# A change to a kernel

A Trainium2 kernel in raw Bass. Each change is traced through the code before it is run; then its result is given, and at the end why.

## The inputs

From the reference program:

~~~python
D_MODEL = 1024
BATCH = 1
SEQ = 512
DEPTH = 2
DEC_BATCH = 8
DEC_SEQ = 1
PAST_LEN = 2048
PAGE_SIZE = 128
N_A_LAYERS = DEPTH // 2
N_B_LAYERS = DEPTH - N_A_LAYERS
GROUP_CH = 16
N_GROUPS = D_MODEL // GROUP_CH
STATE_P = 64
DT_MIN = 0.001
DT_MAX = 0.1
N_HEADS = 16
HEAD_NOPE = 64
HEAD_ROPE = 32
HEAD_V = 64
KV_RANK = 256
Q_RANK = 384
ROPE_BASE = 10000.0
Q_BLOCK = 128
D_FF = 2816
FFN_RES = 0.5
EPS = 1e-6
NEG_BIG = -1e30
kernel_name = "yoco_s5_mla_macaron_step"
~~~

The reference program's inputs, by name, type and shape:

~~~text
x_prompt: float32 [1, 512, 1024]
x_sample: float32 [8, 1, 1024]
state_s5_re: float32 [1, 8, 64, 64]
state_s5_im: float32 [1, 8, 64, 64]
cache_ckv: float32 [160, 128, 256]
cache_kpe: float32 [160, 128, 32]
page_table: int32 [8, 16]
ffn_norm: float32 [2, 2, 1024]
ffn_w_gate: float32 [2, 2, 1024, 2816]
ffn_w_up: float32 [2, 2, 1024, 2816]
ffn_w_down: float32 [2, 2, 2816, 1024]
mix_norm: float32 [2, 1024]
s5_a_re: float32 [1, 64, 64]
s5_a_im: float32 [1, 64, 64]
s5_log_dt: float32 [1, 64]
s5_b_re: float32 [1, 64, 64, 16]
s5_b_im: float32 [1, 64, 64, 16]
s5_c_re: float32 [1, 64, 16, 64]
s5_c_im: float32 [1, 64, 16, 64]
s5_d: float32 [1, 1024]
s5_w_glu_v: float32 [1, 1024, 1024]
s5_w_glu_g: float32 [1, 1024, 1024]
mla_w_dq: float32 [1, 1024, 384]
mla_q_norm: float32 [1, 384]
mla_w_uq: float32 [1, 384, 16, 96]
mla_qn_norm: float32 [1, 64]
mla_qr_norm: float32 [1, 32]
mla_w_o: float32 [1, 1024, 1024]
kv_in_norm: float32 [1024]
kv_w_dkv: float32 [1024, 288]
kv_c_norm: float32 [256]
kv_kpe_norm: float32 [32]
kv_w_uk: float32 [256, 16, 64]
kv_w_uv: float32 [256, 16, 64]
~~~

## The kernel

This version passes the check below. Parts that the changes do not touch are left out, as marked.

~~~python
import math
from contextlib import ExitStack
import numpy as np
import concourse.bass as bass
from concourse import mybir
F32 = mybir.dt.float32
F32R = mybir.dt.float32r
I32 = mybir.dt.int32
BF16 = mybir.dt.bfloat16
ALU = mybir.AluOpType
ACT = mybir.ActivationFunctionType
AX = mybir.AxisListType
P = 128
D = 1024
KD = D // P
SEQ = 512
NB = 8
TOK = SEQ + NB
QTR = TOK // 4
HALF = TOK // 2
FF = 2816
NF = FF // P
HF = NF // 2
# ... lines 24 to 26 left out
NS = 64
L = 8
# ... lines 29 to 31 left out
QP = 4
NPAIR = NG // 2
NH = 16
DN = 64
DR = 32
DQ = DN + DR
DV = 64
R = 256
RT = R // P
QR = 384
QT = QR // P
PAST = 2048
PAGE = 128
NPG = PAST // PAGE
NPOOL = 160
SLOT = PAST // P
SUBS = PAGE // SLOT
SCALE = float(DQ) ** -0.5
# ... lines 50 to 55 stand in the diff
G_KV, G_Q, G_C, G_D, G_QN, G_QR, G_KPE, G_ROWS = 48, 56, 59, 61, 69, 70, 71, 72
C_ID, C_MASK, C_ROT, C_BD = 0, 128, 256, 384
C_COS, C_SIN = 512, 512 + TOK
# ... lines 59 to 61 left out
C_INR = C_IND + HP + 2 * (NH // 2 - 1)
C_S32 = C_INR + HP + 4 * (NH // 4 - 1)
# ... lines 64 to 67 left out
S_STEPS = (3, 2, 1, 0)
T_STEPS = ((0, (0,)), (512, (1,)), (896, (2, 3)))
Q_POS = (0, 2, 1, 3)
# ... lines 71 to 74 left out
NQT = 3 * NH // 4
Q_ORDER = [NH // 2 + g for g in range(NH // 4)] + list(range(NH // 2))
NSS = len(S_STEPS)
# ... lines 78 to 115 left out
class Slots:
# ... lines 117 to 120 left out
    def add(self, name, nk, dmas=1):
# ... lines 122 to 124 left out
    def arrived(self, n):
        return 16 * sum(self.dmas[m] for m in range(n % 2, n + 1, 2))
# ... lines 127 to 172 left out
        self.before = [max((m for m in range(n) if self.buf[m] == self.buf[n]), default=None) for n in range(self.n)]
# ... lines 174 to 190 left out
        self.eng, self.sem, self.n = eng, sem, 0
# ... lines 192 to 195 left out
def yoco_step(nc, inp, out):
    slots = plan()
# ... lines 198 to 202 left out
    with ctx:
        def take(scope, *tensors):
            return [scope.enter_context(nc.sbuf_tensor(*t)) for t in tensors]
        def sem(name):
            return ctx.enter_context(nc.semaphore(name))
# ... lines 208 to 211 left out
        x, sq, ta, tb, cst, gain, cT, kpT, ones, epsc, epsw, sd, rstd, rstc, rbc = take(
# ... lines 213 to 218 left out
        raw = take(ctx, *[(f"raw{j}", [P, HF * P], F32) for j in range(2)])
# ... lines 220 to 223 left out
        be0, lst, pt, slot_row = take(ctx, ("be0", [P, KD, P], F32), ("lst", [P, 3, 4, NPAIR], F32), ("pt", [P, NB], I32), ("slot_row", [P, NB], I32))
# ... lines 225 to 246 left out
        with ExitStack() as s:
            with ExitStack() as m:
                wsh, = take(m, ("wsh", [P, NG, 2 * NS], F32))
            tsh, yr2, stmp, mu = take(
                s, ("tsh", [P, NG, L, GC], F32), ("yr2", [P, 2, SEQ], F32), ("stmp", [P, 2, 512], F32), ("mu", [P, NBK, 4, NPAIR], F32))
        with ExitStack() as s:
            kpad, ckf, kpf, kw, cko, cks = take(s, ("kpad", [P, 18, TOK], F32), ("ckf", [P, RT, TOK], F32),
# ... lines 254 to 261 stand in the diff
                with ExitStack() as a:
                    cqf, _, cqh, cql, qsq, uk, ukT = take(
                        a, ("cqf", [P, QT, TOK], F32), ("after_cq", [P, 4 * SEQ - QT * TOK], F32), ("cqh", [P, QT, TOK], F32R), ("cql", [P, QT, TOK], F32R),
                        ("qsq", [P, 2, TOK], F32), ("uk", [P, RT, NH * DN], F32), ("ukT", [P, NH // 2, RT, P], F32))
                with ExitStack() as a:
                    qs, kk, vv, pp, pT, maskb, identb, mx, nm, sm, rs = take(
# ... lines 268 to 270 left out
            with ExitStack() as m:
                w4h, w4l = take(m, ("w4h", [P, 2, KD * P], F32R), ("w4l", [P, 2, KD * P], F32R))
            with ExitStack() as m:
# ... lines 274 to 280 stand in the diff
                kb2 = be0[:, :, :].rearrange("p k m -> p (k m)")[:, 0:NPG * DR].rearrange("p (g e) -> p g e", g=NPG)
                cb, kb = [cb0, cb1, cb2], [kb0, kb1, kb2]
        ps = ctx.enter_context(nc.psum_tensor("ps", [P, 8, 512], F32))
# ... lines 284 to 295 left out
        nwt, wsel = (tb[:, i, 0:NB * HP].rearrange("p (b h) -> p b h", b=NB) for i in range(2))
# ... lines 297 to 334 left out
        row_rstd = rbc[:, 3 * P:3 * P + NCH]
        same, own_step = row_tmp[:, 0, 0:GC], row_tmp[:, 1, KD * GC:KD * GC + L]
# ... lines 337 to 343 stand in the diff
        cosT, sinT = cst[:, C_COS:C_COS + TOK], cst[:, C_SIN:C_SIN + TOK]
        w_in = [sem("w_in0"), sem("w_in1")]
        w_hi, w_lo, w_used = sem("w_hi"), sem("w_lo"), sem("w_used")
        x_in = [sem(f"x_in{j}") for j in range(5)]
        c_in, g_in, p_in, g_zero, filled = sem("c_in"), sem("g_in"), sem("p_in"), sem("g_zero"), sem("filled")
        id_in, gf_in, x_free = sem("ident_in"), sem("ffn_gain_in"), sem("x_free")
        g_tr, g_rdy, x_tr, x_upd, sq_rdy, ss_done = (sem(n) for n in ("g_tr", "g_rdy", "x_tr", "x_upd", "sq_rdy", "ss_done"))
        std_rdy, rstd_rdy, rb_rdy = sem("std_rdy"), sem("rstd_rdy"), sem("rb_rdy")
        xn_rdy, xh_rdy, xl_rdy = sem("xn_rdy"), sem("xh_rdy"), sem("xl_rdy")
        f_sig, f_g, f_u, f_t, f_h, f_hi, f_lo, g_sig = (sem(n) for n in ("f_sig", "f_g", "f_u", "f_t", "f_h", "f_hi", "f_lo", "g_sig"))
        m_zero, d_o2, t_in = sem("mla_zero"), sem("dec_o_head"), sem("trig_in")
        dch, ach, gch = sem("dch"), sem("ach"), sem("gch")
        pa, pd = sem("par_act"), sem("par_dve")
        s_in, s_s0, s_tr, s_u, s_z, s_w, s_e, s_ls, s_bb, s_bp, s_ctc, s_sb = (sem("s5_" + n) for n in (
            "in", "state_in", "tr", "u", "param_sb", "prepared", "param_ps", "lam_cols", "bb", "bp", "c_powers", "copied"))
        s_wb, s_x, s_xe, s_sc, s_sn, s_tp, s_ct, s_yp, s_ysp, s_y1 = (sem("s5_" + n) for n in (
            "wb", "x", "x_sb", "scan", "sample", "taps_used", "ct", "y_ps", "ys_ps", "y"))
        s_kd, s_y3, s_q5, s_q6, s_q7, s_fp, s_fe, s_fo = (sem("s5_" + n) for n in (
            "taps_d", "y_copied", "ys_out", "ys_hi", "ys_lo", "fin_ps", "fin", "fin_out"))
        k_ev, k_n, k_rot, k_rdy, k_ch, k_cl, k_op, k_oe, k_out = (sem("kv_" + n) for n in (
            "copied", "norm", "rot", "rdy", "hi", "lo", "out_ps", "out_sb", "out"))
        q_c, q_p, q_ev, q_ss, q_sd, q_rs, q_rb, q_ro, q_rot, q_rdy = (sem("q_" + n) for n in (
            "down", "tile", "copied", "ss", "std", "roots", "rb", "roped", "rot", "rdy"))
        l_in, l_tr, l_ev, l_q, l_qe, l_pe, l_s, l_rdy = (sem("lat_" + n) for n in (
            "in", "tr", "ev", "q", "q_sb", "qpe", "snew", "rdy"))
        a_k, a_ke, a_v, a_ve, a_mk, a_s, a_m, a_e, a_p, a_t, a_te, a_to, a_o, a_oh, a_ol, a_kp = (sem("att_" + n) for n in (
# ... lines 370 to 379 stand in the diff
        RW_0, RWSH_0, RTAP_0, RTSH_0, RNEW_0, US_0 = 16, 16, 48, [48, 64], 240, 2
        y_tr, y_sb, y_out = sem("y_tr"), sem("y_sb"), sem("y_out")
# ... lines 382 to 398 left out
        GAIN = {"ffn00": G_FFN[0][0], "s5": G_MIX[0], "ffn01": G_FFN[0][1], "kv": G_KV, "ffn10": G_FFN[1][0],
# ... lines 400 to 405 left out
        DQ0, UQ0, PR0, WO0 = at["dq"], at["uq"], at["quad"], at["wo"]
        def halves(ap):
            return ap.rearrange("p (h t) -> p h t", h=2)
        def banks(b, rows=P):
# ... lines 410 to 419 left out
        def raw_of(name, n):
# ... lines 421 to 433 left out
            k0, m0 = {0: (0, 0), 3: (4, 0), 4: (0, 1), 6: (4, 1)}[j]
# ... lines 435 to 469 left out
        def query_cols(par):
            def part(first, width, at_):
                def of_(buf, as_read=False):
                    rows = buf[par][:, 0:QT * 4 * DQ].rearrange("p (k m) -> p k m", k=QT)
# ... lines 474 to 477 left out
            def rotary(b):
                def of_(buf, as_read=False):
                    rows = buf[par][:, 0:QT * 4 * DQ].rearrange("p (k m) -> p k m", k=QT)
# ... lines 481 to 492 left out
        def chunk_scan(own, tt, tmp, hi, done, evacuated, beside=None):
# ... lines 494 to 547 left out
        def _(sp):
# ... lines 549 to 588 left out
            def load_seven(name, i):
# ... lines 590 to 596 left out
                if kind[0] == "pair":
                    cols = slice(2 * kind[1] * P, 2 * (kind[1] + 1) * P)
# ... lines 599 to 679 left out
            def load_quad(q):
                n, par = PR0 + q, (PR0 + q) % 2
                sp.wait_ge(w_lo, n - 1)
                for o, src in ((0, ukd), (2 * RT, uvd)):
                    sp.dma_start(raw[par][:, o * P:(o + 2 * RT) * P].rearrange("p (t m) -> p t m", t=RT),
                                 src[:, :, 2 * q * P:2 * (q + 1) * P]).then_inc(w_in[par], 16)
# ... lines 686 to 688 left out
            def nope_rows(i):
                for h in range(2):
                    sp.dma_start(qs[0:DN, 2 * (i % 2) + h, :], qq[DN * h:DN * h + DN, i, 0:SEQ]).then_inc(a_qs[i % 2], 16)
            def rope_rows(i):
                sp.wait_ge(q_rdy, i // 2 + 1)
# ... lines 694 to 699 stand in the diff
            for j in range(4):
                sp.dma_start(kk[DN:DQ, j, :], kpT[DN:DQ, 0:SEQ]).then_inc(a_kp, 16)
# ... lines 702 to 704 left out
            for i in range(2, NH // 2):
                if i % 2 == 0 and i // 2 + 1 < NH // 4:
                    load_quad(i // 2 + 1)
                elif i % 2 == 0:
                    load(WO0, WO0 % 2, wo[:, :, 0:P], KD)
# ... lines 710 to 715 stand in the diff
            for d in range(2, KD - 2):
                load(WO0 + d, (WO0 + d) % 2, wo[:, :, d * P:d * P + P], KD)
            sp.wait_ge(d_ol, 1)
            load_seven("ffn11", 0)
            for d in range(KD - 2, KD):
                load(WO0 + d, (WO0 + d) % 2, wo[:, :, d * P:d * P + P], KD)
            loads_seven("ffn11", 1)
            for d0, d1 in ((0, 4), (4, 6), (6, 7), (7, 8)):
                sp.wait_ge(y_sb, d1)
                sp.wait_ge(y_sa, YA_0 + d1)
                cols = slice(d0 * P, d1 * P)
                sp.dma_start(out[0][0].rearrange("(t p) d -> p t d", p=P)[:, :, cols], yo[:, :, cols]).then_inc(y_out, 16)
                if d1 in (4, 7):
                    cols = slice(0 if d1 == 4 else 4 * P, d1 * P)
# ... lines 730 to 736 left out
        def _(act):
# ... lines 738 to 963 left out
            def rows_out(d):
                if d >= 2:
                    act.wait_ge(r_out[d % 2], R_0[d % 2] + 16 * (d // 2))
                own(run(ta[:, d % 2, 0:SEQ].rearrange("p (i m b) -> p i m b", i=L, m=NBK),
                        x[:, d, 0:SEQ].rearrange("p (b m i) -> p i m b", m=NBK, i=L), ACT.Copy,
                        scale=gain[:, GAIN["s5"] + d:GAIN["s5"] + d + 1]))
# ... lines 970 to 1005 left out
            for h in range(2):
                rows = slice(NS * h, NS * h + NS)
# ... lines 1008 to 1014 left out
            def gelu(s):
# ... lines 1016 to 1020 left out
                rows = turned_y[s % 2].rearrange("p (j q h c) -> p h q j c", j=L, q=QP, h=2)
# ... lines 1022 to 1122 left out
            act.wait_ge(q_ss, NQT)
            act.wait_ge(filled, 4)
            run(sd[:, 0:2 * P].rearrange("p (b t) -> p b t", b=2), ps[:, 4:6, 0:P], ACT.Sqrt, bias=epsc[:, 1:2])
            run(rstd[DEC, 0:2 * NB].rearrange("p (b t) -> p b t", b=2), ps[DEC, 4:6, P:P + NB], ACT.Sqrt, bias=epsc[DEC, 1:2]).then_inc(q_sd, 1)
# ... lines 1127 to 1133 left out
            keys(1)
            run(identb[:, :], ident, ACT.Copy)
# ... lines 1136 to 1148 stand in the diff
                if i >= 2:
                    act.wait_ge(a_t, 6 * (i - 1))
                for h in range(2):
                    last = run(prob(i, h, t), ps[:, 2 * (n % 2) + h, 0:P * (t + 1)], ACT.Exp,
                               bias=nm[:, i % 2, t, h:h + 1], scale=root_p[:, t, 2 * i + h:2 * i + h + 1], accum_out=sm[:, i % 2, t, h:h + 1])
                last.then_inc(a_e, 1)
# ... lines 1155 to 1162 left out
            def weighted(i):
                act.wait_ge(a_o, i + 1)
# ... lines 1165 to 1179 stand in the diff
                    his(PR0 + i // 2 + 2)
                if more:
# ... lines 1182 to 1185 left out
                if more:
                    softmax(i + 1, 1)
                if i + 2 < NH // 2:
                    keys(i + 2)
                probs(i, 2)
# ... lines 1191 to 1208 stand in the diff
                        run(w4h[:, j, :], raw[(WO0 + j) % 2][:, 0:KD * P], ACT.Copy).then_inc(w_hi, 1)
# ... lines 1210 to 1219 stand in the diff
            run(mrow[:, :, :], mrow[:, :, :], ACT.Exp, scale=SCALE)
            run(nrow[:, :], nrow[:, :], ACT.Exp, scale=SCALE).then_inc(d_we, 1)
            act.wait_ge(d_l, 1)
            run(lat_rows, ps[:, 5, :].rearrange("p (g l) -> p g l", g=NB // NQ), ACT.Copy).then_inc(d_le, 1)
            act.wait_ge(d_of, 1)
            run(xh[:, :, SEQ:TOK], of[:, :, :], ACT.Copy).then_inc(d_oh, 1)
            for d in range(KD):
                if d < 2:
                    n = WO0 + 4 + d
                    act.wait_ge(w_in[n % 2], slots.arrived(n))
                    act.wait_ge(w_used, WO0 + d + 1)
                    run(wh[n % 2][:, 0:KD * P], raw[n % 2][:, 0:KD * P], ACT.Copy).then_inc(w_hi, 1)
# ... lines 1232 to 1235 left out
                elif d == KD - 1:
                    high_freed("ffn11", "wo")
                    act.wait_ge(x_upd, UPD["wo"] + KD)
# ... lines 1239 to 1242 left out
        def _(dve):
            own = Chain(dve, dch)
            V = nc.vector
            tt, stt, ts, copy = V.tensor_tensor, V.scalar_tensor_tensor, V.tensor_scalar, V.tensor_copy
# ... lines 1247 to 1745 left out
            def values(q, part):
# ... lines 1747 to 1753 left out
                copy(vv[:, q % 2, 2 * part:2 * part + 2, :], ps[:, bank, :].rearrange("p (t m) -> p t m", t=2)).then_inc(a_ve, 1)
            dve.wait_ge(q_rb, DEC_RB)
            q_new = qq[:, :, SEQ:TOK]
            tt(q_new, q_new, ps[:, 6, 0:NQT * NB].rearrange("p (i b) -> p i b", b=NB), ALU.mult).then_inc(q_ro, 1)
# ... lines 1758 to 1760 left out
            ts(sd[:, 0:P], ps[:, 7, 0:P], SCALE, None, ALU.mult)
            own(ts(sd[:, P:2 * P], ps[:, 7, 0:P], -SCALE, None, ALU.mult))
            scaled(1)
            dve.wait_ge(m_zero, 1)
# ... lines 1765 to 1771 stand in the diff
            scaled(3)
            los(PR0 + 1)
            values(0, 1)
            def maximum(i, n):
                t = S_STEPS[n]
                step = i * NSS + n
# ... lines 1778 to 1790 left out
            def probs(i, f):
# ... lines 1792 to 1797 left out
                copy(pT[:, h, c:c + w], ps[:, 4 + f % 2, 0:w]).then_inc(a_to, 1)
            def weighted(i):
                dve.wait_ge(a_oh, i + 1)
                tt(xl[:, i, 0:SEQ], ps[:, 6, :], xh[:, i, 0:SEQ], ALU.subtract).then_inc(a_ol, 1)
            maximum(0, 0)
            for n in range(1, NSS):
# ... lines 1804 to 1818 stand in the diff
                    los(PR0 + (i + 1) // 2 + (2 if i > 1 else 1))
                if i >= 1:
                    weighted(i - 1)
                probs(i, 1)
                if more:
# ... lines 1824 to 1826 left out
                probs(i, 3)
                if more:
# ... lines 1829 to 1836 stand in the diff
                if 2 <= i < NH // 2 - 2:
# ... lines 1838 to 1874 stand in the diff
            tt(mrow[:, :, :], mrow[:, :, :], grow1[:, :].unsqueeze(1).to_broadcast([NB, NQ, HP]), ALU.subtract).then_inc(d_w, 1)
            dve.wait_ge(d_we, 1)
            own(tt(lrow[:, :, :], lrow[:, :, :], mrow[:, :, :], ALU.mult))
            own(V.tensor_reduce(trow[:, :], lrow[:, :, :].rearrange("p q h -> p h q"), AX.X, ALU.add))
            own(tt(trow[:, :], trow[:, :], nrow[:, :], ALU.add))
            own(V.reciprocal(grow1[:, :], trow[:, :]))
            own(tt(nrow[:, :], nrow[:, :], grow1[:, :], ALU.mult))
            tt(mrow[:, :, :], mrow[:, :, :], grow1[:, :].unsqueeze(1).to_broadcast([NB, NQ, HP]), ALU.mult)
            tt(own_w[:, :, :], nrow[:, :].unsqueeze(1).to_broadcast([NB, NB, HP]), eye, ALU.mult).then_inc(d_ws, 1)
# ... lines 1884 to 1890 stand in the diff
            dve.wait_ge(d_fin, 1)
            for r in range(RT):
                own(tt(new, nwt[:, :, 0:NH], cT[:, r, SEQ:TOK].unsqueeze(2).to_broadcast([P, NB, NH]), ALU.mult))
                last = tt(olat[:, r, :, :], new, ps[:, 5 + r, 0:NB * HP].rearrange("p (b h) -> p b h", b=NB)[:, :, 0:NH], ALU.add)
                if r < RT - 1:
                    own(last)
            last.then_inc(d_fin, 1)
# ... lines 1898 to 1904 stand in the diff
            for d in range(KD):
                if d < 2:
                    los(WO0 + d + 4)
                elif 4 <= d < KD - 2:
                    los(WO0 + d + 2)
                elif d == KD - 2:
                    seven_lo("ffn11", 0)
                elif d == KD - 1:
                    dve.wait_ge(x_upd, UPD["wo"] + d)
                    for k in range(KD - 1):
# ... lines 1915 to 1922 stand in the diff
            low("ffn11", KD - 1, GEN["ffn11"] + KD - 1)
            seven("ffn11")
        @block.tensor
        def _(pe):
            mm = nc.tensor.matmul
# ... lines 1928 to 1944 left out
            X = (xh, xl, 0)
            def turn(dst, src, rows=P):
                return nc.tensor.transpose(dst, src, ident[0:rows, 0:rows])
# ... lines 1948 to 1984 left out
            def dense(name, n, bank, k, src, first, last):
                h_, l_ = src
                cols = slice(k * P, k * P + P)
# ... lines 1988 to 1993 left out
            def seven(name):
# ... lines 1995 to 2006 left out
                def seventh(p, j, mat, bank, first):
                    n = sv.start[p] + j
                    for k in range(4):
                        cols = slice((4 * mat + k) * P, (4 * mat + k + 1) * P)
# ... lines 2011 to 2401 left out
            def query(i):
# ... lines 2403 to 2408 left out
                for k in range(QT):
                    if i == 0:
                        pe.wait_ge(xl_rdy, XQ + k + 1)
                    for o, (w, srcs) in enumerate(((wh, (cqh, cql)), (wl, (cqh,)))):
                        cols = w[n % 2][:, k * 4 * DQ + m * P:k * 4 * DQ + m * P + P]
# ... lines 2414 to 2472 left out
            def values(q, part):
# ... lines 2474 to 2480 left out
                for t in range(2):
                    rows = slice((2 * part + t) * P, (2 * part + t + 1) * P)
# ... lines 2483 to 2558 left out
            def latent_queries():
                pe.wait_ge(q_ro, DEC_Q)
                for r in range(RT):
                    for i in range(NH // 2):
                        c = (r * (NH // 2) + i) * NB
                        for h in range(2):
                            got = mm(ps[:, 6 + h, c:c + NB], ukT[DN * h:DN * h + DN, i, r, :], qq[DN * h:DN * h + DN, i, SEQ:TOK],
                                     start=True, stop=True, skip_group_check=True)
                got.then_inc(l_q, 1)
            def new_scores():
# ... lines 2569 to 2576 stand in the diff
            decode_roots()
            spread_roots(0)
            pe.wait_ge(q_rs, ROOT_ROWS)
            turn(ps[:, 7, 0:P], rstc[:, 0:P]).then_inc(q_rot, 1)
# ... lines 2581 to 2587 left out
            new_scores()
            for n in range(NSS):
# ... lines 2590 to 2610 stand in the diff
                    scores(i + 1, 0)
                if i >= 1:
                    weighted(i - 1)
                turned_probs(i, 0)
                if more:
# ... lines 2616 to 2619 left out
                if more:
                    scores(i + 1, 2)
                turned_probs(i, 2)
# ... lines 2623 to 2670 stand in the diff
                if b >= 1:
                    pe.wait_ge(d_pe, b)
# ... lines 2673 to 2700 stand in the diff
            for g in range(NB // NQ):
                for c in range(NQ):
                    got = mm(ps[HP * c:HP * c + HP, 5, g * R:g * R + R], wsel[:, NQ * g + c, :], ob[:, NQ * g + c, :],
                             start=True, stop=True, skip_group_check=True)
            got.then_inc(d_l, 1)
            wo_half(2, 0, 5, KD)
            pe.wait_ge(d_le, 1)
            for r in range(RT):
                for g in range(NB // NQ):
                    got = turn(ps[:, 5 + r, g * P:g * P + P], lat_rows[:, g, r * P:r * P + P])
            got.then_inc(d_l, 1)
            wo_half(3, 0, 0, 4)
            pe.wait_ge(d_fin, 2)
# ... lines 2714 to 2720 stand in the diff
            pe.wait_ge(d_ol, 1)
            for d in range(KD):
                if d < 4:
                    wo_half(d, 1, 0, KD)
                else:
                    pe.wait_ge(x_upd, UPD["wo"] + d - 1)
                    product(WO0 + d, (WO0 + d) % 2, KD, X, 2 * (d % 2), free=d == KD - 1)
# ... lines 2728 to 2731 left out
        def _(pool):
            own = Chain(pool, gch)
            G = nc.gpsimd
            G.memset(grow[:, :], 0.0).then_inc(g_zero, 1)
            G.memset(ones[:, :], 1.0).then_inc(filled, 1)
            G.memset(epsc[:, 0:1], EPS).then_inc(filled, 1)
            pool.wait_ge(g_zero, 1)
            rows = [(0, 32, inp["ffn_norm"].rearrange("l s (k p) -> (l s k) p", p=P)),
# ... lines 2740 to 2788 left out
            for r in range(2):
                for h in range(2):
                    rows = slice(NS * h, NS * h + NS)
# ... lines 2792 to 2858 left out
            pool.wait_ge(k_oe, 1)
            pool.dma_start(out[6][0].rearrange("(t p) r -> p t r", p=P), cko[:, :, 0:R]).then_inc(k_out, 16)
            pool.dma_start(out[7][0].rearrange("(t p) r -> p t r", p=P), cko[:, :, R:R + DR]).then_inc(k_out, 16)
# ... lines 2862 to 2869 stand in the diff
            def rows_of(b):
                return bass.IndirectOffsetOnAxis(ap=slot_row[:, b:b + 1], axis=0)
# ... lines 2872 to 2878 stand in the diff
                j = b % 3
                if b == 0:
# ... lines 2881 to 2884 left out
                elif b == 2:
                    pool.wait_ge(a_ol, NH // 2)
                else:
                    pool.wait_ge(d_o, b - 2)
                pool.indirect_dma_start(cb[j][:, :, :].rearrange("p s r -> p (s r)"), None,
                                        inp["cache_ckv"].rearrange("n (u s) r -> (n u) (s r)", s=SLOT), rows_of(b)).then_inc(d_in[j], 16)
# ... lines 2891 to 2905 left out
def kernel(**inputs):
# ... lines 2907 to 2911 left out
    inp = {name: nc.dram_tensor(name, a.shape, mybir.dt.from_np(a.dtype), kind="ExternalInput").ap()
# ... lines 2913 to 2917 left out
~~~

## The check

Each version is built for the chip and then run in the instruction-level simulator with its race detector on. The run must end, and the outputs must be finite and agree with the reference within bounds. A version can fail by a data race, a semaphore race, a deadlock, NaN or inf, wrong values, a read of memory that it has not written, or a refusal by the build. The simulator fills memory that was never written with NaN and refuses most reads of bytes that still belong to an earlier tile.

## Change 1, to the kernel above

~~~diff
--- before.py
+++ after.py
@@ -50,6 +50,10 @@
 HP = 32
 NQ = P // HP
 KB = PAST // NQ
+NJ = R // DR + 1
+PAIRS = tuple((2 * k, 2 * k + 1) for k in range(R // DR // 2)) + ((NJ - 1,),)
+NT = len(PAIRS)
+WO_BANK = ((7, 4), (1, 0), (2, 5), (3, 6))
 NEG = -1e30
 G_FFN = [[0, 8], [16, 24]]
 G_MIX = [32, 40]
@@ -254,8 +258,8 @@
                                                 ("kpf", [P, TOK], F32), ("kw", [P, RT + 1, TOK], F32),
                                                 ("cko", [P, 4, R + DR], F32), ("cks", [NB, R + DR], F32))
         with ExitStack() as s:
-            qlat, qpe, snew = take(s, ("qlat", [P, RT, NB, HP], F32), ("qpe", [P, NB, 4, HP], F32),
-                                   ("snew", [NB, NB, HP], F32))
+            qlat, qrep, snew = take(s, ("qlat", [P, RT, NB, NH], F32), ("qrep", [P, NJ, NB * NH + NH], F32),
+                                    ("snew", [NB, NB, HP], F32))
             with ExitStack() as m:
                 qq, chh, chl, _ = take(m, ("qq", [P, NQT, TOK], F32), ("chh", [P, RT, TOK], F32R),
                                        ("chl", [P, RT, TOK], F32R), ("after_ch", [P, AFTER_CH], F32))
@@ -274,7 +278,7 @@
                 cb0, kb0, cb1, kb1 = take(m, ("cb0", [P, NPG, R], F32), ("kb0", [P, NPG, DR], F32),
                                           ("cb1", [P, NPG, R], F32), ("kb1", [P, NPG, DR], F32))
                 cbT, cb2, mb, nmb, lb, ob, mrow, lrow, grow1, nrow, trow, own_s, own_w = take(
-                    m, ("cbT", [P, RT, PAST], F32), ("cb2", [P, NPG, R], F32), ("mb", [P, NB], F32), ("nmb", [P, NB], F32),
+                    m, ("cbT", [P, NJ - 1, KB], F32), ("cb2", [P, NPG, R], F32), ("mb", [P, NB], F32), ("nmb", [P, NB], F32),
                     ("lb", [P, NB], F32), ("ob", [P, NB, R], F32),
                     ("mrow", [NB, NQ, HP], F32), ("lrow", [NB, NQ, HP], F32), ("grow1", [NB, HP], F32),
                     ("nrow", [NB, HP], F32), ("trow", [NB, HP], F32), ("own_s", [NB, HP], F32), ("own_w", [NB, NB, HP], F32))
@@ -337,7 +341,7 @@
         uv = cb[2][:, :, :].rearrange("p g r -> p (g r)")[:, 0:RT * NH * DV].rearrange("p (t m) -> p t m", t=RT)
         pb = ta[:, 0, 0:KB]
         pbT = ta[:, 1, 0:NQ * P].rearrange("p (m q) -> p m q", m=NQ)
-        kbT = tb[:, 0, 0:4 * P].rearrange("p (g k) -> p g k", g=4)
+        kbT = tb[:, 0, 0:KB]
         of = sq[:, 0, 0:NH // 2 * NB].rearrange("p (i b) -> p i b", b=NB)
         olat = sq[:, 1, 0:RT * NB * NH].rearrange("p (r b h) -> p r b h", r=RT, b=NB)
         ident = cst[:, C_ID:C_ID + P]
@@ -370,10 +374,10 @@
             "k", "k_sb", "v", "v_sb", "mask", "s", "max", "exp", "p", "tr", "tr_a", "tr_d", "o", "oh", "ol", "kpe"))
         a_qs = [sem("att_qs0"), sem("att_qs1")]
         d_in, d_kin = [sem(f"dec_in{j}") for j in range(3)], [sem(f"pool_in{j}") for j in range(3)]
-        d_uv, d_pt, d_t, d_ta, d_td, d_s, d_m, d_e, d_pt2, d_pe, d_o, d_oe, d_rt, d_w, d_we, d_ws, d_wp, d_l, d_fin, d_of, d_oh, d_ol = (
-            sem("dec_" + n) for n in ("uv", "pt", "tr", "tr_a", "tr_d", "s", "max", "exp", "p_tr", "p_sb", "o", "o_sb", "rows",
+        d_uv, d_pt, d_t, d_s, d_m, d_e, d_pt2, d_pe, d_o, d_oe, d_rt, d_w, d_we, d_ws, d_wp, d_l, d_fin, d_of, d_oh, d_ol = (
+            sem("dec_" + n) for n in ("uv", "pt", "tr", "s", "max", "exp", "p_tr", "p_sb", "o", "o_sb", "rows",
                                       "logw", "w", "w_norm", "w_ps", "lat_ps", "fin", "of", "oh", "ol"))
-        d_le = sem("dec_lat_rows")
+        d_le, d_q = sem("dec_lat_rows"), sem("dec_q_rows")
         r_in, RI_0 = [sem("s5_rows_in0"), sem("s5_rows_in1"), x_in[3], x_in[4]], [0, 0, 16, 16]
         r_out, R_0 = [s_in, p_in], [64, 48]
         r_w, r_wsh, r_tap, r_tsh, r_new, s_us = x_in[2], gf_in, c_in, [x_in[4], c_in], g_in, g_tr
@@ -694,6 +698,12 @@
                 for h in range(2):
                     r0 = DN * h + DR * (i % 2)
                     sp.dma_start(qs[DN:DQ, 2 * (i % 2) + h, :], qq[r0:r0 + DR, NH // 2 + i // 2, 0:SEQ]).then_inc(a_qs[i % 2], 16)
+            def latent_rows(i):
+                if i == 0:
+                    sp.wait_ge(l_qe, 1)
+                for q in range(NQ):
+                    sp.dma_start(qrep[DR * i:DR * i + DR, q:NJ - 1:NQ, 0:NB * NH],
+                                 qlat[DR * q:DR * q + DR, :, :, :].rearrange("p r b h -> p r (b h)")).then_inc(d_q, 16)
             sp.wait_ge(q_ev, NQT)
             nope_rows(0)
             sp.wait_ge(q_ss, NQT)
@@ -710,6 +720,8 @@
                 sp.wait_ge(a_s, (i - 1) * NSS)
                 nope_rows(i)
                 rope_rows(i)
+                if i - 2 < NQ:
+                    latent_rows(i - 2)
             load(WO0 + 1, (WO0 + 1) % 2, wo[:, :, P:2 * P], KD)
             sp.wait_ge(d_o, NB - 2)
             sp.dma_start(uv[:, :, :], uvd).then_inc(d_uv, 16)
@@ -1136,13 +1148,13 @@
             run(maskb[:, :], cst[:, C_MASK:C_MASK + P], ACT.Copy).then_inc(a_mk, 1)
             his(PR0 + 1)
             act.wait_ge(l_q, 1)
-            act.wait_ge(m_zero, 1)
             for h in range(2):
                 for r in range(RT):
                     last = run(qlat[:, r, :, h:NH:2], ps[:, 6 + h, r * NH // 2 * NB:(r + 1) * NH // 2 * NB].rearrange("p (i b) -> p b i", b=NB), ACT.Copy)
             last.then_inc(l_qe, 1)
             act.wait_ge(l_s, 1)
-            run(snew[:, :, :], ps[0:NB, 6, 0:NB * HP].rearrange("p (b h) -> p b h", b=NB), ACT.Copy).then_inc(l_rdy, 1)
+            act.wait_ge(m_zero, 1)
+            run(snew[:, :, 0:NH], ps[0:NB, 6, 0:NB * NH].rearrange("p (b h) -> p b h", b=NB), ACT.Copy).then_inc(l_rdy, 1)
             def softmax(i, n):
                 t = S_STEPS[n]
                 act.wait_ge(a_m, i * NSS + n + 1)
@@ -1165,15 +1177,6 @@
                 run(xh[:, i, 0:SEQ], ps[:, 6, :], ACT.Copy).then_inc(a_oh, 1)
             for n in range(NSS):
                 softmax(0, n)
-            def turned(b, q):
-                act.wait_ge(d_t, b * 9 + q + 1)
-                if b >= 1:
-                    act.wait_ge(d_s, b)
-                src = ps[:, (0, 1, 7)[(b * 9 + q) % 3], :]
-                if q < 8:
-                    run(cbT[:, q // 4, (q % 4) * 512:(q % 4) * 512 + 512], src, ACT.Copy).then_inc(d_ta, 1)
-                else:
-                    run(kbT[:, :, :], src.rearrange("p (g k) -> p g k", g=4), ACT.Copy).then_inc(d_ta, 1)
             for i in range(NH // 2):
                 more = i + 1 < NH // 2
                 if i % 2 == 0 and more:
@@ -1191,18 +1194,10 @@
                 if more:
                     softmax(i + 1, 2)
                     softmax(i + 1, 3)
-                else:
-                    turned(0, 0)
                 probs(i, 4)
-            turned(0, 2)
-            turned(0, 4)
             weighted(NH // 2 - 1)
-            turned(0, 6)
-            turned(0, 8)
             for b in range(NB):
-                if b + 1 < NB:
-                    turned(b + 1, 0)
-                else:
+                if b == NB - 1:
                     act.wait_ge(d_o, NB - 1)
                     for j in range(2):
                         act.wait_ge(w_in[(WO0 + j) % 2], slots.arrived(WO0 + 2 + j))
@@ -1210,10 +1205,13 @@
                 act.wait_ge(d_m, b + 1)
                 if b >= 1:
                     act.wait_ge(d_pt2, b)
-                run(pb, ps[:, 2 + b % 2, :], ACT.Exp, bias=nmb[:, b:b + 1], scale=SCALE, accum_out=lb[:, b:b + 1]).then_inc(d_e, 1)
-                if b + 1 < NB:
-                    for q in range(2, 9, 2):
-                        turned(b + 1, q)
+                run(pb.rearrange("p (m i k) -> p i m k", m=NQ, i=NQ),
+                    ps[:, 0:NQ, P * (b % 2):P * (b % 2) + P].rearrange("p i (m k) -> p i m k", m=NQ),
+                    ACT.Exp, bias=nmb[:, b:b + 1], scale=SCALE, accum_out=lb[:, b:b + 1]).then_inc(d_e, 1)
+                act.wait_ge(d_pt2, b + 1)
+                if b >= 1:
+                    act.wait_ge(d_o, b)
+                run(pbT[:, :, :], ps[:, 4, :].rearrange("p (m q) -> p m q", m=NQ), ACT.Copy).then_inc(d_pe, 1)
                 act.wait_ge(d_o, b + 1)
                 run(ob[:, b, :], ps[:, 5 + b % 2, 0:R], ACT.Copy).then_inc(d_oe, 1)
             act.wait_ge(d_w, 1)
@@ -1765,7 +1763,7 @@
             dve.wait_ge(q_ro, DEC_Q)
             for k in range(4):
                 for h in range(4):
-                    last = copy(qpe[DR * k:DR * k + DR, :, k, Q_POS[h]:NH:4], qq[DR * h:DR * h + DR, NH // 2:NQT, SEQ:TOK].rearrange("p g b -> p b g"))
+                    last = copy(qrep[DR * k:DR * k + DR, NJ - 1, 0:NB * NH].rearrange("p (b h) -> p b h", b=NB)[:, :, Q_POS[h]:NH:4], qq[DR * h:DR * h + DR, NH // 2:NQT, SEQ:TOK].rearrange("p g b -> p b g"))
             last.then_inc(l_pe, 1)
             values(0, 0)
             scaled(2)
@@ -1804,15 +1802,25 @@
                 maximum(0, n)
                 normalise(0, n - 1)
             normalise(0, NSS - 1)
-            def turned(b, q):
-                dve.wait_ge(d_t, b * 9 + q + 1)
+            def turned(b, k):
+                if k == 0:
+                    dve.wait_ge(d_in[b % 3], (b // 3 + 1) * 16)
+                elif k == NT - 1:
+                    dve.wait_ge(d_kin[b % 3], (b // 3 + 1) * 16)
                 if b >= 1:
-                    dve.wait_ge(d_s, b)
-                copy(cbT[:, q // 4, (q % 4) * 512:(q % 4) * 512 + 512], ps[:, (0, 1, 7)[(b * 9 + q) % 3], :]).then_inc(d_td, 1)
+                    dve.wait_ge(d_s, (b - 1) * NT + k + 1)
+                if k == NT - 1:
+                    V.transpose(kbT, kb[b % 3][:, :, :].rearrange("p s e -> p (s e)")).then_inc(d_t, 1)
+                else:
+                    j0, j1 = PAIRS[k][0], PAIRS[k][-1] + 1
+                    V.transpose(cbT[:, j0:j1, :].rearrange("p j (s k) -> p j s k", k=DR),
+                                cb[b % 3][:, :, DR * j0:DR * j1].rearrange("p s (j e) -> p j s e", e=DR)).then_inc(d_t, 1)
             for i in range(NH // 2):
                 more = i + 1 < NH // 2
                 if more:
                     maximum(i + 1, 0)
+                else:
+                    turned(0, 0)
                 if i == 0:
                     values(1, 0)
                 if i in (1, 2, 4, 6):
@@ -1829,8 +1837,6 @@
                     normalise(i + 1, 1)
                     maximum(i + 1, 3)
                     normalise(i + 1, 2)
-                else:
-                    turned(0, 1)
                 probs(i, 5)
                 if i == 0:
                     values(1, 1)
@@ -1838,37 +1844,32 @@
                     values(i // 2 + 1, i % 2)
                 if more:
                     normalise(i + 1, 3)
-            turned(0, 3)
-            turned(0, 5)
+            turned(0, 1)
             weighted(NH // 2 - 1)
-            turned(0, 7)
+            for k in range(2, NT):
+                turned(0, k)
             def wide_lo(j):
                 dve.wait_ge(w_hi, WO0 + 3 + j)
                 tt(w4l[:, j, :], raw[(WO0 + j) % 2][:, 0:KD * P], w4h[:, j, :], ALU.subtract).then_inc(w_lo, 1)
             for b in range(NB):
-                dve.wait_ge(d_s, b + 1)
-                own(V.tensor_reduce(mb[:, b:b + 1], ps[:, 2 + b % 2, :], AX.X, ALU.max))
+                if b + 1 < NB:
+                    turned(b + 1, 0)
+                dve.wait_ge(d_s, (b + 1) * NT)
+                own(V.tensor_reduce(mb[:, b:b + 1], ps[:, 0:NQ, P * (b % 2):P * (b % 2) + P], AX.XY, ALU.max))
                 ts(nmb[:, b:b + 1], mb[:, b:b + 1], -SCALE, None, ALU.mult).then_inc(d_m, 1)
                 if b + 1 < NB:
-                    turned(b + 1, 1)
-                    turned(b + 1, 3)
+                    for k in range(1, NT):
+                        turned(b + 1, k)
                 else:
                     wide_lo(0)
-                dve.wait_ge(d_pt2, b + 1)
-                if b >= 1:
-                    dve.wait_ge(d_o, b)
-                copy(pbT[:, :, :], ps[:, 4, :].rearrange("p (m q) -> p m q", m=NQ)).then_inc(d_pe, 1)
-                if b + 1 < NB:
-                    turned(b + 1, 5)
-                    turned(b + 1, 7)
                 if b == 1:
                     dve.wait_ge(l_rdy, 1)
                     eye = ident[0:NB, 0:NB].unsqueeze(2).to_broadcast([NB, NB, HP])
                     own(tt(own_w[:, :, :], snew[:, :, :], eye, ALU.mult))
                     own(V.tensor_reduce(own_s[:, :], own_w[:, :, :].rearrange("p b h -> p h b"), AX.X, ALU.add))
             dve.wait_ge(d_rt, 1)
-            copy(mrow[:, :, :], ps[0:NB, 7, 0:P].rearrange("p (q h) -> p q h", q=NQ))
-            own(copy(lrow[:, :, :], ps[0:NB, 7, P:2 * P].rearrange("p (q h) -> p q h", q=NQ)))
+            copy(mrow[:, :, :], ps[0:NB, 0, 0:P].rearrange("p (q h) -> p q h", q=NQ))
+            own(copy(lrow[:, :, :], ps[0:NB, 0, P:2 * P].rearrange("p (q h) -> p q h", q=NQ)))
             own(V.tensor_reduce(grow1[:, :], mrow[:, :, :].rearrange("p q h -> p h q"), AX.X, ALU.max))
             own(tt(grow1[:, :], grow1[:, :], own_s[:, :], ALU.max))
             tt(nrow[:, :], own_s[:, :], grow1[:, :], ALU.subtract)
@@ -1884,7 +1885,7 @@
             dve.wait_ge(d_wp, 1)
             tt(wsel[:, :, :], cst[:, C_S32:C_S32 + HP].unsqueeze(1).to_broadcast([P, NB, HP]),
                ps[:, 4, 0:NB].unsqueeze(2).to_broadcast([P, NB, HP]), ALU.mult).then_inc(d_fin, 1)
-            own(copy(nwt[:, :, :], ps[:, 7, NB * HP:2 * NB * HP].rearrange("p (b h) -> p b h", b=NB)))
+            own(copy(nwt[:, :, :], ps[:, 0, NB * HP:2 * NB * HP].rearrange("p (b h) -> p b h", b=NB)))
             wide_lo(1)
             dve.wait_ge(d_l, 2)
             new = ta[:, 0, 0:NB * NH].rearrange("p (b h) -> p b h", b=NB)
@@ -1898,7 +1899,7 @@
             dve.wait_ge(d_o2, 1)
             for h in range(2):
                 last = copy(of[DV * h:DV * h + DV, :, :],
-                            ps[DV * h:DV * h + DV, 7, 0:NH * NB].rearrange("p (n b h) -> p n b h", n=NH // 2, b=NB)[:, :, :, h])
+                            ps[DV * h:DV * h + DV, 0, 0:NH * NB].rearrange("p (n b h) -> p n b h", n=NH // 2, b=NB)[:, :, :, h])
             last.then_inc(d_of, 1)
             dve.wait_ge(d_oh, 1)
             tt(xl[:, :, SEQ:TOK], of[:, :, :], xh[:, :, SEQ:TOK], ALU.subtract).then_inc(d_ol, 1)
@@ -1915,8 +1916,8 @@
                         low("ffn11", k, GEN["ffn11"] + k)
                 dve.wait_ge(w_used, WO0 + d + 1)
                 if d < 4:
-                    tt(x[:, d, 0:HALF], x[:, d, 0:HALF], ps[:, d, 0:HALF], ALU.add)
-                    tt(x[:, d, HALF:TOK], x[:, d, HALF:TOK], ps[:, d + 4, 0:HALF], ALU.add).then_inc(x_upd, 1)
+                    tt(x[:, d, 0:HALF], x[:, d, 0:HALF], ps[:, WO_BANK[d][0], 0:HALF], ALU.add)
+                    tt(x[:, d, HALF:TOK], x[:, d, HALF:TOK], ps[:, WO_BANK[d][1], 0:HALF], ALU.add).then_inc(x_upd, 1)
                 else:
                     tt(halves(x[:, d, :]), halves(x[:, d, :]), banks(2 * (d % 2)), ALU.add).then_inc(x_upd, 1)
             dve.wait_ge(x_upd, UPD["wo"] + KD)
@@ -2569,8 +2570,8 @@
                 pe.wait_ge(l_qe, 1)
                 pe.wait_ge(l_pe, 1)
                 for r in range(RT):
-                    mm(ps[0:NB, 6, 0:NB * HP], cT[:, r, SEQ:TOK], qlat[:, r, :, :].rearrange("p b h -> p (b h)"), start=r == 0, stop=False)
-                got = mm(ps[0:NB, 6, 0:NB * HP], kpT[0:DR, SEQ:TOK], qpe[0:DR, :, 0, :], start=False, stop=True)
+                    mm(ps[0:NB, 6, 0:NB * NH], cT[:, r, SEQ:TOK], qlat[:, r, :, :].rearrange("p b h -> p (b h)"), start=r == 0, stop=False)
+                got = mm(ps[0:NB, 6, 0:NB * NH], kpT[0:DR, SEQ:TOK], qrep[0:DR, NJ - 1, 0:NB * NH], start=False, stop=True)
                 got.then_inc(l_s, 1)
             keys(0)
             keys(1)
@@ -2590,21 +2591,22 @@
                 scores(0, n)
                 if n % 2:
                     values(1, n // 2)
-            def turned(b, q):
-                j, n = b % 3, b * 9 + q
-                if q == 0:
-                    pe.wait_ge(d_in[j], (b // 3 + 1) * 16)
-                    pe.wait_ge(d_kin[j], (b // 3 + 1) * 16)
-                if n >= 3:
-                    b0, q0 = divmod(n - 3, 9)
-                    pe.wait_ge(d_td if q0 % 2 else d_ta, (4 if q0 % 2 else 5) * b0 + q0 // 2 + 1)
-                for s in range(4):
-                    if q < 8:
-                        src = cb[j][:, 4 * (q % 4) + s, (q // 4) * P:(q // 4) * P + P]
-                    else:
-                        src = kb[j][:, 4 * s:4 * s + 4, :].rearrange("p g e -> p (g e)")
-                    got = turn(ps[:, (0, 1, 7)[n % 3], s * P:s * P + P], src)
-                got.then_inc(d_t, 1)
+            def cache_scores(b, k):
+                if b == 0 and k == 0:
+                    pe.wait_ge(d_q, 16 * NQ * NQ)
+                    pe.wait_ge(a_e, NH // 2 * NSS)
+                if b >= 2 and k == 0:
+                    pe.wait_ge(d_e, b - 1)
+                pe.wait_ge(d_t, b * NT + k + 1)
+                cols = slice(P * (b % 2), P * (b % 2) + P)
+                for j in PAIRS[k]:
+                    for c in range(NQ):
+                        for i in range(NQ):
+                            rows = slice(DR * i, DR * i + DR)
+                            keys_ = kbT if j == NJ - 1 else cbT[:, j, :]
+                            got = mm(ps[HP * c:HP * c + HP, i, cols], qrep[rows, j, NH * b:NH * b + HP], keys_[rows, P * c:P * c + P],
+                                     start=j == 0, stop=j == NJ - 1, skip_group_check=True)
+                got.then_inc(d_s, 1)
             for i in range(NH // 2):
                 more = i + 1 < NH // 2
                 if more:
@@ -2623,48 +2625,42 @@
                 if more:
                     scores(i + 1, 3)
                 turned_probs(i, 3)
-                if not more:
-                    turned(0, 0)
                 turned_probs(i, 4)
-                if not more:
-                    turned(0, 1)
                 turned_probs(i, 5)
                 if 2 <= i < NH // 2 - 2:
                     values(i // 2 + 1, i % 2)
-            for q in range(2, 6):
-                turned(0, q)
+            cache_scores(0, 0)
             weighted(NH // 2 - 1)
-            for q in range(6, 9):
-                turned(0, q)
+            for k in range(1, NT):
+                cache_scores(0, k)
             def wo_half(d, half, k0, k1):
                 pe.wait_ge(w_lo, WO0 + d + 1)
                 hi_, lo_ = (wh[(WO0 + d) % 2], wl[(WO0 + d) % 2]) if d < 2 else (w4h[:, d - 2], w4l[:, d - 2])
                 for k in range(k0, k1):
                     for m, (w, srcs_) in enumerate(((hi_, (xh, xl)), (lo_, (xh,)))):
                         for s, src in enumerate(srcs_):
-                            got = mm(ps[:, d + 4 * half, 0:HALF], w[:, k * P:k * P + P], src[:, k, half * HALF:half * HALF + HALF],
+                            got = mm(ps[:, WO_BANK[d][half], 0:HALF], w[:, k * P:k * P + P], src[:, k, half * HALF:half * HALF + HALF],
                                      start=k == 0 and m == 0 and s == 0, stop=k == KD - 1 and m == 1)
                 if half == 1:
                     got.then_inc(w_used, 1)
+            def cache_weighted(b, m0, m1):
+                if m0 == 0:
+                    pe.wait_ge(d_pe, b + 1)
+                    if b >= 2:
+                        pe.wait_ge(d_oe, b - 1)
+                    elif b == 1:
+                        pe.wait_ge(a_ol, NH // 2)
+                for m in range(m0, m1):
+                    for c in range(NQ):
+                        got = mm(ps[HP * c:HP * c + HP, 5 + b % 2, 0:R], pbT[:, m, HP * c:HP * c + HP], cb[b % 3][:, NQ * c + m, :],
+                                 start=m == 0, stop=m == NQ - 1, skip_group_check=True)
+                if m1 == NQ:
+                    got.then_inc(d_o, 1)
             for b in range(NB):
-                j = b % 2
-                pe.wait_ge(d_ta, 5 * (b + 1))
-                pe.wait_ge(d_td, 4 * (b + 1))
-                if b >= 2:
-                    pe.wait_ge(d_e, b - 1)
-                for r in range(RT):
-                    for c in range(NQ):
-                        mm(ps[HP * c:HP * c + HP, 2 + j, :], qlat[:, r, b, :], cbT[:, r, KB * c:KB * c + KB],
-                           start=r == 0, stop=False, skip_group_check=True)
-                for s_ in range(4):
-                    for c in range(NQ):
-                        got = mm(ps[HP * c:HP * c + HP, 2 + j, s_ * P:s_ * P + P], qpe[:, b, s_, :], kbT[:, c, :],
-                                 start=False, stop=True, skip_group_check=True)
-                got.then_inc(d_s, 1)
-                if b + 1 < NB:
-                    for q in range(4):
-                        turned(b + 1, q)
-                if b == NB - 1:
+                more = b + 1 < NB
+                if more:
+                    cache_scores(b + 1, 0)
+                else:
                     pe.wait_ge(a_ol, NH // 2)
                     wo_half(0, 0, 0, KD)
                 pe.wait_ge(d_e, b + 1)
@@ -2673,28 +2669,24 @@
                 for m in range(NQ):
                     got = turn(ps[:, 4, m * P:m * P + P], pb[:, m * P:m * P + P])
                 got.then_inc(d_pt2, 1)
-                if b + 1 < NB:
-                    for q in range(4, 9):
-                        turned(b + 1, q)
+                if more:
+                    cache_scores(b + 1, 1)
                 else:
-                    turn(ps[0:NB, 7, 0:P], mb[:, :])
-                    turn(ps[0:NB, 7, P:2 * P], lb[:, :]).then_inc(d_rt, 1)
+                    turn(ps[0:NB, 0, 0:P], mb[:, :])
+                    turn(ps[0:NB, 0, P:2 * P], lb[:, :]).then_inc(d_rt, 1)
                     wo_half(1, 0, 0, 3)
-                pe.wait_ge(d_pe, b + 1)
-                if b >= 2:
-                    pe.wait_ge(d_oe, b - 1)
-                elif b == 1:
-                    pe.wait_ge(a_ol, NH // 2)
-                for m in range(NQ):
-                    for c in range(NQ):
-                        got = mm(ps[HP * c:HP * c + HP, 5 + j, 0:R], pbT[:, m, HP * c:HP * c + HP], cb[b % 3][:, 4 * c + m, :],
-                                 start=m == 0, stop=m == NQ - 1, skip_group_check=True)
-                got.then_inc(d_o, 1)
+                cache_weighted(b, 0, NQ // 2)
+                if more:
+                    cache_scores(b + 1, 2)
+                cache_weighted(b, NQ // 2, NQ)
+                if more:
+                    cache_scores(b + 1, 3)
+                    cache_scores(b + 1, 4)
             wo_half(1, 0, 3, KD)
             wo_half(2, 0, 0, 3)
             pe.wait_ge(d_ws, 1)
             turn(ps[:, 4, 0:NB], mrow[:, :, :].rearrange("p q h -> p (q h)"), NB)
-            mm(ps[:, 7, NB * HP:2 * NB * HP], ones[0:NB, :], own_w[:, :, :].rearrange("p b h -> p (b h)"), start=True, stop=True).then_inc(d_wp, 1)
+            mm(ps[:, 0, NB * HP:2 * NB * HP], ones[0:NB, :], own_w[:, :, :].rearrange("p b h -> p (b h)"), start=True, stop=True).then_inc(d_wp, 1)
             wo_half(2, 0, 3, 5)
             pe.wait_ge(d_fin, 1)
             pe.wait_ge(d_oe, NB)
@@ -2714,7 +2706,7 @@
             pe.wait_ge(d_uv, 16)
             for i in range(NH // 2):
                 for r in range(RT):
-                    got = mm(ps[:, 7, 16 * i:16 * i + 16], uv[:, r, i * P:i * P + P], olat[:, r, :, 2 * i:2 * i + 2],
+                    got = mm(ps[:, 0, 16 * i:16 * i + 16], uv[:, r, i * P:i * P + P], olat[:, r, :, 2 * i:2 * i + 2],
                              start=r == 0, stop=r == RT - 1, skip_group_check=True)
             got.then_inc(d_o2, 1)
             wo_half(3, 0, 4, KD)
@@ -2862,8 +2854,8 @@
             pool.dma_start(out[8][:, 0, :], cks[:, 0:R]).then_inc(k_out, 16)
             pool.dma_start(out[9][:, 0, :], cks[:, R:R + DR]).then_inc(k_out, 16)
             pool.wait_ge(x_upd, UPD["ffn10"] + KD)
-            G.memset(qlat[:, :, :, :], 0.0)
-            G.memset(qpe[:, :, :, :], 0.0).then_inc(m_zero, 1)
+            G.memset(qrep[:, :, NB * NH:NB * NH + NH], 0.0)
+            G.memset(snew[:, :, :], 0.0).then_inc(m_zero, 1)
             pool.wait_ge(d_pt, 16 * SUBS)
             pool.wait_ge(c_in, 48)
             own(G.tensor_scalar(slot_row[:, :], pt[:, :], float(SUBS), cst[:, C_SUB:C_SUB + 1], ALU.mult, ALU.add))
@@ -2872,7 +2864,7 @@
             def keys(b):
                 j = b % 3
                 if b >= 3:
-                    pool.wait_ge(d_t, 9 * (b - 2))
+                    pool.wait_ge(d_t, NT * (b - 2))
                 pool.indirect_dma_start(kb[j][:, :, :].rearrange("p s e -> p (s e)"), None,
                                         inp["cache_kpe"].rearrange("n (u s) e -> (n u) (s e)", s=SLOT), rows_of(b)).then_inc(d_kin[j], 16)
             def pages(b):
~~~

### Trace

1. Hunks in diff order.
- Constants: NJ=9, PAIRS=(0,1),(2,3),(4,5),(6,7),(8,), NT=5, and a bank map WO_BANK.
- `qlat` narrows to 16 heads; `qpe` becomes `qrep` [P,9,144]; `cbT` becomes [P,8,512]; `kbT` is a flat 512 columns.
- Semaphores d_ta and d_td go; d_q comes.
- SP: `latent_rows` copies qlat into qrep, incrementing d_q.
- ACT: qlat no longer waits m_zero; snew does; `turned` goes; exp reads banks 0-3; the pbT copy moves here.
- DVE: rotary queries go to qrep; `turned` uses V.transpose; the max reads banks 0-3; row, nwt and d_o2 reads move from bank 7 to bank 0; output reads follow WO_BANK.
- PE: new `cache_scores` and `cache_weighted`; the loop is reordered; bank 7 users move to bank 0.
- Pool: memsets of qrep's padding and snew; the key wait becomes NT*(b-2).

2. Is qrep fully written before it is read? `latent_rows(i)` runs for i=0..3. `q:NJ-1:NQ` names j=q and q+4, matched to r=0,1 of partitions 32q..32q+31, so j=4r+q. There are sixteen DMAs of 16, so d_q reaches 256, and PE waits for `16 * NQ * NQ` = 256, the full count. Slot 8, columns 0..127, comes from the DVE copies under l_pe. At b=7 the slice is 112:144, so columns 128..143 must be written too. Pool writes them before m_zero; ACT waits m_zero before snew and before every softmax; PE waits `a_e` 32. That chain closes the padding read.

3. Is snew's unwritten half read? DVE multiplies all 32 heads. Pool clears all of snew, ACT then writes 0:NH after m_zero, and DVE waits l_rdy. Closed. The score output is 8*16=128 columns for both terms.

4. Sizes: old qlat, qpe, snew are 2048+4096+1024=7168 bytes; new ones are 1024+5184+1024=7232. Growth is 64 bytes per partition; cbT stays 16384. The total cannot be formed because AFTER_CH is not printed, so it carries no finding.

5. Does the layout agree from transpose to values? DVE transposes 32x32 blocks independently, so kbT[32i+e, 32s+k] = kb[32i+k, s, e], and cbT has the same form for each j. Product (c,i) uses columns 128c+32m+k, meaning s=4c+m. Exp writes pb at m*128+32i+k. PE turns block m, so partition 32i+k meets `cb[...][:, NQ * c + m, :]`. The slots agree.

6. Does `turned(0,0)` overwrite live attention data at i=7? DVE has by then finished maximum and normalise for step 7, since i=6 ends with `normalise(i + 1, 3)`. All score products have therefore been consumed, leaving qs and kk dead. What else lies under cbT depends on AFTER_CH, which is left out.

7. Can the loop deadlock? For b=0, DVE's `turned(1,0)` needs d_s 1, given by cache_scores(0,0). The max needs d_s 5, and PE issues all five pairs first. PE then needs d_t 6, already given. PE waits d_e 1, from ACT after d_m 1. `turned(1,1)` needs d_s 2. ACT's pbT copy needs d_pt2 1; PE's weighted product needs d_pe 1. At b=3, keys(3) waits d_t 5 and pages(3) waits d_o 1, both from b=0. At b=7 no further turned call exists, and d_s 40 was produced in trip 6. No cycle appears among the printed waits.

8. Do the row tiles collide inside TensorE? Row group i writes bank i, and column group c writes partitions 32c..32c+31. Different row tiles use different banks, as the Trainium skill's PSUM page requires. `start=j == 0` clears bits of the bank on that quadrant, including the other half of the columns; that half's group for b-1 has already stopped, and its data is kept. Closed.

9. Are the new score reads separated by bank from the next scores' writes? Old scores for b lay in bank `2 + j`, so b and b+1 used banks 2 and 3. New scores for b occupy columns 128*(b%2).. of all four banks 0..3. Now b=0:
- DVE runs `turned(b + 1, 0)` first, giving d_t=6, then waits d_s 5, then reduces `ps[:, 0:NQ, 0:128]`.
- PE, after cache_scores(0,4) brings d_s to 5, goes straight to `cache_scores(b + 1, 0)`. For b+1=1 the `d_e` line is not taken, and the `k == 0` waits belong to b==0 only. Its one wait is `d_t` 1*5+0+1 = 6, already satisfied.
- PE then writes columns 128..255 of banks 0..3 on all quadrants. Nothing makes it wait for d_m 1.

10. Does a later line order it? `pe.wait_ge(d_e, b + 1)` stands after that call, so only pairs 1 to 4 lie behind the exp. In the middle trip b=3, cache_scores(4,0) waits `d_e` 3, which is the exp of b=2, and d_t 21, issued before the reduction of b=3. The same reduction and the exp of b=3 read banks 0..3 unordered against it. At b=6 the call for 7 waits d_e 6, again one step too old. At b=7 there is no next score, and bank 7 is used for wo_half. Thus seven trips have the pattern. Bytes are disjoint, so values survive on an address view.

11. Does disjointness by columns suffice? The PSUM page says that TensorE writing and VectorE or ScalarE reading one bank and quadrant at once raises PSUM_COLLISION, even at disjoint columns, and asks for guards by bank and quadrant. Both accesses cover all quadrants of banks 0..3. The reduction and the product are released by the same d_s event, so they overlap naturally.

12. Remaining bank moves: wo_half(1,0) uses bank 1 after d_e 8. Bank 0 holds rows, then nwt, then d_o2, separated by d_rt, d_ws, d_wp, d_fin 2 and d_o2. wo_half(1,1) into bank 0 waits d_ol. Products for d=4 in banks 0 and 1 wait x_upd 3, past d=1; d=5 in 2 and 3 waits 4, past d=3. These close.

13. Weighing: layout, counts and waits for data agree. The standing fault is the bank overlap of cache_scores(b+1,0) with the max and exp of b, present from b=0 with no ordering wait. The uncertain part is whether the detector judges PSUM by bank or only by bytes. The forecast is a PSUM bank conflict reported as a race.

Verdict before the run: it fails with a data race (chance of passing: 30 in 100).

### Result

The version failed with a data race.

~~~text
PsumBankConflict: PSUM bank conflict (core 0): PE WRITE(ps) and the earlier DVE READ(ps) both use PSUM bank 0, partitions 0-31, and nothing orders them: the earlier instruction is DVE instruction #1391 and engine PE is only synchronized with DVE instructions through #1390.
Prior Instruction I-6129 : DVE TensorReduce wait:S[dec_s]>=5 out=[dt.float32@mb_set:[[8, 128], [1, 1]]] in=[dt.float32@ps_set:[[4096, 128], [512, 4], [1, 128]]] op=AluOpType.max axis=AxisListType.XY  update:S[dch]++1
Current Instruction I-19059 :  PE Matmult wait:S[dec_tr]>=6 out=[dt.float32@ps_set+128:[[4096, 32], [1, 128]]] in=[dt.float32@cbT_set:[[4096, 32], [1, 128]], dt.float32@qrep_set+16:[[1296, 32], [1, 32]]] start_tensor_calc=True stop_tensor_calc=False tile_size=(32, 32) tile_position=(0, 0) 
~~~

## Trying a fix

Steps 9 and 10 found it: PE I-19059, released by `dec_tr` 6, writes bank 0 while DVE TensorReduce I-6129 (#1391) reads it. `cache_scores(b,0)` must wait for the exp of b-1, which follows `d_m`; one wait there covers all seven next-score calls.

~~~diff
--- before.py
+++ after.py
@@ -2596,6 +2596,6 @@
                     pe.wait_ge(d_q, 16 * NQ * NQ)
                     pe.wait_ge(a_e, NH // 2 * NSS)
-                if b >= 2 and k == 0:
-                    pe.wait_ge(d_e, b - 1)
+                if b >= 1 and k == 0:
+                    pe.wait_ge(d_e, b)
                 pe.wait_ge(d_t, b * NT + k + 1)
                 cols = slice(P * (b % 2), P * (b % 2) + P)
~~~

`d_e` b follows the exp of b-1, which waits for `d_m` and so for the reduction; both readers of banks 0 to 3 finish before PE writes again. No cycle arises: that exp needs only `d_m` b and `d_pt2` b-1, both issued without scores of b. The same count already gates the turns that follow. A bank or lifetime fault in the tail, hidden so far, or a fault resting on left-out lines remains the main risk. Chance of passing: 77 in 100.

The patched version passed the check.

The run confirms that the conflict is gone and that no second fault shows in the check; the patched version was not run on a chip. The patch cures the fault: exp also reads banks 0 to 3, so its count is the one needed. It gives up the overlap of the next page's pair 0 with the max and exp, which leaves the alternating columns without a use. Moving `cache_scores(b + 1, 0)` below `pe.wait_ge(d_e, b + 1)` would give the same order.

## Why change 1 failed

The deciding rule is in the Trainium skill's PSUM page: engines are kept apart by bank and 32-partition quadrant, not by address. Before the change whole banks alternated, `2 + j` with `j = b % 2`, and the scores of page b+1 were issued in trip b+1, behind trip b's `pe.wait_ge(d_e, b + 1)`. By that page a chip would be harmed too wherever the two accesses run at once: a collision error and mostly wrong reads, even at disjoint columns.

The trace in hindsight. Steps 9, 10 and 11 decided it.

One false statement, in step 11: "The reduction and the product are released by the same d_s event". The reduction waits for `d_s` 5; the product waits for `d_t` 6, whose transpose DVE issues before the reduction, and follows PE's own issue order. The overlap still stands.

Step 13's doubt, whether the detector judges by bank or by bytes, is settled: it reported disjoint columns of one bank, and named the quadrant. Steps 4 and 6 left the AFTER_CH space open. The build shows that the sizes fit, and the patched version ran to the end with no conflict over what lies under `cbT`. The same run bears out the bank moves of step 12 and the absence of a cycle in step 7, with the one stronger wait added.

To carry over. When a double buffer in PSUM moves from alternating banks to alternating columns of the same banks, recheck every wait that let the next write start early: TensorE must then wait for the VectorE and ScalarE reads of that bank and quadrant.
